# Early load of the first attention-output block for the MLA output projection, with the SBUF budget of the latent phase rearranged to make room

A Trainium2 kernel in Tile, reviewed for correctness before it was run.

## The reference

~~~python
import math
import jax, jax.numpy as jnp
from jax import lax
import numpy as np
D_MODEL = 1024
BATCH = 1
SEQ = 1024
DEPTH = 2
CHUNK = 64
Q_BLOCK = 128
N_MIXERS = 2
N_A = (DEPTH + 1) // 2
N_B = DEPTH // 2
MLA_HEADS = 8
MLA_NOPE = 128
MLA_ROPE = 64
MLA_V = 128
MLA_Q_RANK = 384
MLA_KV_RANK = 256
MLA_IN = MLA_Q_RANK + MLA_KV_RANK + MLA_ROPE
ROPE_THETA = 10000.0
DIFF_HEADS = 8
DIFF_HEAD_DIM = 64
DIFF_V = 2 * DIFF_HEAD_DIM
DIFF_IN = 3 * DIFF_HEADS * 2 * DIFF_HEAD_DIM
D_FF = -(-8 * D_MODEL // (3 * 256)) * 256
ALPHA = (2 * DEPTH) ** 0.25
BETA = (8 * DEPTH) ** -0.25
LN_EPS = 1e-5
RMS_EPS = 1e-6
NEG_BIG = -1e30
kernel_name = "hybrid_mla_diffattn_deepnorm_encoder"
def _layernorm(x, g, b):
    x32 = x.astype(jnp.float32)
    mu = jnp.mean(x32, axis=-1, keepdims=True)
    var = jnp.mean(jnp.square(x32 - mu), axis=-1, keepdims=True)
    y = (x32 - mu) * lax.rsqrt(var + LN_EPS) * g.astype(jnp.float32) + b.astype(jnp.float32)
    return y.astype(x.dtype)
def _rmsnorm(x, g):
    x32 = x.astype(jnp.float32)
    y = x32 * lax.rsqrt(jnp.mean(jnp.square(x32), axis=-1, keepdims=True) + RMS_EPS)
    return (y * g.astype(jnp.float32)).astype(x.dtype)
def _chunk_mask(q_start, seq):
    q_idx = q_start + jnp.arange(Q_BLOCK)
    k_idx = jnp.arange(seq)
    return (k_idx[None, :] // CHUNK) <= (q_idx[:, None] // CHUNK)
def _rope_tables(seq, dtype):
    inv_freq = ROPE_THETA ** (-jnp.arange(0, MLA_ROPE, 2, dtype=jnp.float32) / MLA_ROPE)
    ang = jnp.arange(seq, dtype=jnp.float32)[:, None] * inv_freq[None, :]
    return jnp.cos(ang).astype(dtype), jnp.sin(ang).astype(dtype)
def _apply_rope(x, cos, sin):
    x1, x2 = jnp.split(x, 2, axis=-1)
    return jnp.concatenate([x1 * cos - x2 * sin, x1 * sin + x2 * cos], axis=-1)
def _to_blocks(t, n_blocks):
    b = t.shape[0]
    t = t.reshape((b, n_blocks, Q_BLOCK) + t.shape[2:])
    return jnp.moveaxis(t, 1, 0)
def _from_blocks(t):
    t = jnp.moveaxis(t, 0, 1)
    return t.reshape((t.shape[0], t.shape[1] * t.shape[2]) + t.shape[3:])
def _mla_mixer(x, w_in, g_q, g_kv, w_uq, w_ukv, w_o):
    b, s, _ = x.shape
    h = x @ w_in
    c_q, c_kv, k_rope = jnp.split(h, [MLA_Q_RANK, MLA_Q_RANK + MLA_KV_RANK], axis=-1)
    c_q = _rmsnorm(c_q, g_q)
    c_kv = _rmsnorm(c_kv, g_kv)
    q = (c_q @ w_uq).reshape(b, s, MLA_HEADS, MLA_NOPE + MLA_ROPE)
    q_nope, q_rope = q[..., :MLA_NOPE], q[..., MLA_NOPE:]
    kv = (c_kv @ w_ukv).reshape(b, s, MLA_HEADS, MLA_NOPE + MLA_V)
    k_nope, v = kv[..., :MLA_NOPE], kv[..., MLA_NOPE:]
    cos, sin = _rope_tables(s, x.dtype)
    q_rope = _apply_rope(q_rope, cos[:, None, :], sin[:, None, :])
    k_rope = _apply_rope(k_rope, cos, sin)
    scale = (MLA_NOPE + MLA_ROPE) ** -0.5
    n_blocks = s // Q_BLOCK
    def block(args):
        i, qn_b, qr_b = args
        logits = (jnp.einsum('bqhd,bkhd->bhqk', qn_b, k_nope, preferred_element_type=jnp.float32)
                  + jnp.einsum('bqhd,bkd->bhqk', qr_b, k_rope, preferred_element_type=jnp.float32))
        logits = jnp.where(_chunk_mask(i * Q_BLOCK, s), logits * scale, NEG_BIG)
        p = jax.nn.softmax(logits, axis=-1)
        o = jnp.einsum('bhqk,bkhd->bqhd', p.astype(v.dtype), v, preferred_element_type=jnp.float32)
        return o.astype(x.dtype)
    o = lax.map(block, (jnp.arange(n_blocks), _to_blocks(q_nope, n_blocks), _to_blocks(q_rope, n_blocks)))
    o = _from_blocks(o).reshape(b, s, MLA_HEADS * MLA_V)
    return o @ w_o
def _diff_mixer(x, w_in, lam_q1, lam_k1, lam_q2, lam_k2, g_sub, w_o, lambda_init):
    b, s, _ = x.shape
    qk_w = DIFF_HEADS * 2 * DIFF_HEAD_DIM
    h = x @ w_in
    q, k, v = jnp.split(h, [qk_w, 2 * qk_w], axis=-1)
    q = q.reshape(b, s, DIFF_HEADS, 2, DIFF_HEAD_DIM)
    k = k.reshape(b, s, DIFF_HEADS, 2, DIFF_HEAD_DIM)
    v = v.reshape(b, s, DIFF_HEADS, DIFF_V)
    f32 = jnp.float32
    lam = (jnp.exp(jnp.sum(lam_q1.astype(f32) * lam_k1.astype(f32)))
           - jnp.exp(jnp.sum(lam_q2.astype(f32) * lam_k2.astype(f32))) + lambda_init)
    slopes = jnp.exp2(-8.0 * jnp.arange(1, DIFF_HEADS + 1, dtype=f32) / DIFF_HEADS)
    scale = DIFF_HEAD_DIM ** -0.5
    n_blocks = s // Q_BLOCK
    k_pos = jnp.arange(s)
    def block(args):
        i, q_b = args
        q_pos = i * Q_BLOCK + jnp.arange(Q_BLOCK)
        dist = jnp.abs(q_pos[:, None] - k_pos[None, :]).astype(f32)
        logits = jnp.einsum('bqhmd,bkhmd->bmhqk', q_b, k, preferred_element_type=f32) * scale
        logits = logits - slopes[:, None, None] * dist
        logits = jnp.where(_chunk_mask(i * Q_BLOCK, s), logits, NEG_BIG)
        p = jax.nn.softmax(logits, axis=-1)
        a = p[:, 0] - lam * p[:, 1]
        o = jnp.einsum('bhqk,bkhe->bqhe', a.astype(v.dtype), v, preferred_element_type=f32)
        return o.astype(x.dtype)
    o = lax.map(block, (jnp.arange(n_blocks), _to_blocks(q, n_blocks)))
    o = _from_blocks(o)
    o = _rmsnorm(o, g_sub) * (1.0 - lambda_init)
    return o.reshape(b, s, DIFF_HEADS * DIFF_V) @ w_o
def _swiglu(x, w_gu, w_down):
    gate, up = jnp.split(x @ w_gu, 2, axis=-1)
    return (jax.nn.silu(gate) * up) @ w_down
def setup_inputs(seed: int = 0) -> dict:
    key = jax.random.key(seed)
    ks = jax.random.split(key, 24)
    n = jax.random.normal
    f = jnp.float32
    d = D_MODEL
    return {
        "x": n(ks[0], (BATCH, SEQ, d), f),
        "mla_w_in": n(ks[1], (N_A, d, MLA_IN), f) * d ** -0.5,
        "mla_g_q": 1.0 + 0.02 * n(ks[2], (N_A, MLA_Q_RANK), f),
        "mla_g_kv": 1.0 + 0.02 * n(ks[3], (N_A, MLA_KV_RANK), f),
        "mla_w_uq": n(ks[4], (N_A, MLA_Q_RANK, MLA_HEADS * (MLA_NOPE + MLA_ROPE)), f) * MLA_Q_RANK ** -0.5,
        "mla_w_ukv": n(ks[5], (N_A, MLA_KV_RANK, MLA_HEADS * (MLA_NOPE + MLA_V)), f) * MLA_KV_RANK ** -0.5,
        "mla_w_o": n(ks[6], (N_A, MLA_HEADS * MLA_V, d), f) * (MLA_HEADS * MLA_V) ** -0.5 * BETA,
        "diff_w_in": n(ks[7], (N_B, d, DIFF_IN), f) * d ** -0.5,
        "diff_lam_q1": 0.1 * n(ks[8], (N_B, DIFF_HEAD_DIM), f),
        "diff_lam_k1": 0.1 * n(ks[9], (N_B, DIFF_HEAD_DIM), f),
        "diff_lam_q2": 0.1 * n(ks[10], (N_B, DIFF_HEAD_DIM), f),
        "diff_lam_k2": 0.1 * n(ks[11], (N_B, DIFF_HEAD_DIM), f),
        "diff_g_sub": 1.0 + 0.02 * n(ks[12], (N_B, DIFF_V), f),
        "diff_w_o": n(ks[13], (N_B, DIFF_HEADS * DIFF_V, d), f) * (DIFF_HEADS * DIFF_V) ** -0.5 * BETA,
        "ln_mix_g": 1.0 + 0.02 * n(ks[14], (DEPTH, d), f),
        "ln_mix_b": 0.02 * n(ks[15], (DEPTH, d), f),
        "ffn_w_gu": n(ks[16], (DEPTH, d, 2 * D_FF), f) * d ** -0.5,
        "ffn_w_down": n(ks[17], (DEPTH, D_FF, d), f) * D_FF ** -0.5 * BETA,
        "ln_ffn_g": 1.0 + 0.02 * n(ks[18], (DEPTH, d), f),
        "ln_ffn_b": 0.02 * n(ks[19], (DEPTH, d), f),
    }
def reference(x, mla_w_in, mla_g_q, mla_g_kv, mla_w_uq, mla_w_ukv, mla_w_o,
              diff_w_in, diff_lam_q1, diff_lam_k1, diff_lam_q2, diff_lam_k2, diff_g_sub, diff_w_o,
              ln_mix_g, ln_mix_b, ffn_w_gu, ffn_w_down, ln_ffn_g, ln_ffn_b):
    h = x
    for i in range(DEPTH):
        j = i // N_MIXERS
        if i % N_MIXERS == 0:
            mix = _mla_mixer(h, mla_w_in[j], mla_g_q[j], mla_g_kv[j], mla_w_uq[j], mla_w_ukv[j], mla_w_o[j])
        else:
            lambda_init = 0.8 - 0.6 * math.exp(-0.3 * i)
            mix = _diff_mixer(h, diff_w_in[j], diff_lam_q1[j], diff_lam_k1[j], diff_lam_q2[j], diff_lam_k2[j],
                              diff_g_sub[j], diff_w_o[j], lambda_init)
        h = _layernorm(ALPHA * h + mix, ln_mix_g[i], ln_mix_b[i])
        h = _layernorm(ALPHA * h + _swiglu(h, ffn_w_gu[i], ffn_w_down[i]), ln_ffn_g[i], ln_ffn_b[i])
    return h
_drawn_inputs = setup_inputs
def setup_inputs(seed=0):
    import zlib
    import numpy as np
    out = dict(_drawn_inputs(seed))
    spreads = {}
    factors = {'mla_g_q': 8.0, 'mla_g_kv': 8.0, 'diff_lam_k1': 8.0, 'diff_lam_q2': 8.0, 'diff_g_sub': 8.0}
    for name, (base, spread) in spreads.items():
        noise = np.random.default_rng([zlib.crc32(name.encode()), seed]).standard_normal(out[name].shape)
        drawn = base * np.exp(spread * noise) if base else spread * noise
        out[name] = __import__('jax').numpy.asarray(drawn.astype(out[name].dtype))
    for name, factor in factors.items():
        out[name] = (out[name] * factor).astype(out[name].dtype)
    return out
~~~

## The kernel before

This version passed the check below.

Parts that the change does not touch are left out, as marked.

~~~python
import itertools
import math
from contextlib import ExitStack
import concourse.bass as bass
import concourse.tile as tile
from concourse import mybir
from concourse._compat import with_exitstack
F32 = mybir.dt.float32
F32R = mybir.dt.float32r
AF = mybir.ActivationFunctionType
ALU = mybir.AluOpType
PSUM = bass.MemoryType.PSUM
DRAM = bass.MemoryType.DRAM
P = 128
S = 1024
D = 1024
NTB = S // P
KD = D // P
H = 8
RQ = 384
RKV = 256
NQ = RQ // P
NKV = RKV // P
ROPE = 64
DFF = 2816
NFF = DFF // P
ALPHA = 4.0 ** 0.25
LN_EPS = 1e-5
RMS_EPS = 1e-6
MLA_SCALE = float(192.0 ** -0.5)
LAMBDA_INIT = 0.8 - 0.6 * math.exp(-0.3)
BIGF = 3.0e38
PS_BUFS = (4, 2, 2)
PS_BUFS_A = (2, 3, 3)
PS_BUFS_B = (3, 2, 2, 1)
LAST_ORDER = (6, 7, 4, 5, 2, 3, 0, 1)
# ... lines 37 to 69 left out
):
    nc = tc.nc
    V, A, G, T = nc.vector, nc.scalar, nc.gpsimd, nc.tensor
    cp = ctx.enter_context(tc.tile_pool(name="cp", bufs=1))
    sp = ctx.enter_context(tc.tile_pool(name="sp", bufs=8))
    ident = cp.tile([P, P], F32, tag="ident", name="ident")
    ones = cp.tile([P, P], F32, tag="ones", name="ones")
    cst = cp.tile([P, 48], F32, tag="cst", name="cst")
    edge = ctx.enter_context(tc.tile_pool(name="edge", bufs=1, side="right"))
    late = edge.tile([P, 504], F32, tag="edge", name="edge")
    wp = ctx.enter_context(tc.tile_pool(name="wp", bufs=3))
    big = ctx.enter_context(tc.tile_pool(name="big", bufs=5))
    ps, ps_bufs, ps_stack = None, None, None
    def banks(name, bufs):
# ... lines 84 to 87 left out
        ps = ps_stack.enter_context(tc.tile_pool(name=name, bufs=1, space=PSUM, reuse_waits="tile"))
    banks("ps0", PS_BUFS_A)
    dr = ctx.enter_context(tc.tile_pool(name="dr", bufs=1, space=DRAM))
# ... lines 91 to 97 left out
    def big_tile(name, dt=F32R):
        return big.tile([P, 2, 1024], dt, tag="big", name=name)
    def ps_s(name):
        return ps.tile([P, 512], F32, tag="s", bufs=ps_bufs[0], name=name)
    def ps_m(name):
        return ps.tile([P, 512], F32, tag="m", bufs=ps_bufs[1], name=name)
    def ps_t(name):
        return ps.tile([P, 512], F32, tag="t", bufs=ps_bufs[2], name=name)
    def ps_o(name):
        return ps.tile([P, 512], F32, tag="o", bufs=ps_bufs[3], name=name) if len(ps_bufs) > 3 else ps_m(name)
# ... lines 108 to 111 left out
    def small(name, n=1):
        return sp.tile([P, 2], F32, tag="small", name=name, bufs=22)[:, :n]
    newest = {}
    def load_w(src, cols, name, hi=None, lo=None, eng=None, raw=None, after=()):
        if raw is None:
            raw = wp.tile([P, 1024], F32, tag="wr", bufs=2, name=f"r_{name}")
        nc.sync.dma_start(raw[:, :cols], src)
        if hi is None:
            hi = wp.tile([P, 1024], F32R, tag="wh", name=f"h_{name}")
            lo = wp.tile([P, 1024], F32R, tag="wl", name=f"l_{name}")
        i = A.copy(hi[:, :cols], raw[:, :cols])
        j = (eng or G).tensor_tensor(lo[:, :cols], raw[:, :cols], f32(hi[:, :cols]), ALU.subtract)
        for k, key in zip((i, j), after):
            behind(k.ins, newest[key])
        return hi, lo
    def load_pairs(src, name):
        raw = wp.tile([P, 1024], F32, tag="wr", bufs=2, name=f"r_{name}")
        nc.sync.dma_start(raw, src)
        rows = []
        for i, tag in enumerate(("wh", "wl")):
            t = wp.tile([P, 2, 2, 256], F32R, tag=tag, name=f"{tag[1]}_{name}")
# ... lines 133 to 145 left out
    def bcast_row(pool, src, n, name, tag, eng=None):
        t = pool.tile([P, n], F32, tag=tag, name=name, bufs=1)
        (eng or nc.gpsimd).dma_start(t, src.partition_broadcast(P))
        return t
    def behind(i, j):
        tc.add_manual_dep(
# ... lines 152 to 154 left out
        )
    def layer_norm(z, sums, junk, y, g, b, name, dst):
        nmu = small(f"nmu_{name}", 2)
        V.tensor_scalar(nmu[:, 0:1], sums[:, 0:1], sums[:, 1:2], -1.0 / (32 * D), ALU.add, ALU.mult)
        V.tensor_scalar(nmu[:, 1:2], sums[:, 0:1], sums[:, 1:2], -1.0 / D, ALU.add, ALU.mult)
        ssq = small(f"ssq_{name}", 2)
        squares = [
            A.activation(
                junk[i], z[:, i * 512:(i + 1) * 512], AF.Square,
                bias=nmu[:, 0:1], scale=1.0 / 32, accum_out=ssq[:, i:i + 1],
            )
# ... lines 166 to 173 left out
        nc.sync.dma_start(dst, y)
        return squares[0].ins, centred.ins
    def to_xT(y, xT, tb, name, where):
        hf, c = tb // 4, (tb % 4) * P
# ... lines 178 to 186 left out
    def new_xT(pool, name):
        t = {
            (p, hf): pool.tile([P, KD, 512], F32R, tag=f"xT{p}{hf}", name=f"xT{p}{hf}_{name}")
# ... lines 190 to 192 left out
    def softmax_block(lp, q_pass, s_bias, i, scale, name):
# ... lines 194 to 196 left out
        l = lp.tile([P, 1024], F32, tag="l", name=f"l_{name}")
# ... lines 198 to 207 left out
        sm = small(f"sm_{name}")
        newest["exp"] = A.activation(l[:, :n], l[:, :n], AF.Exp, bias=mx, scale=-1.0, accum_out=sm).ins
        r = small(f"r_{name}")
        V.reciprocal(r, sm)
        return l, r
    def transpose_block(ptp, pts, l, i, name):
        qc = (i % 2) * P
        for jq in range(i // 4 + 1):
# ... lines 216 to 220 left out
            for jp in range(2 * jq, 2 * jq + (nj + 1) // 2):
                n = min(2, i + 1 - 2 * jp)
                if i % 2 == 0:
                    pts[jp] = ptp.tile([P, 2, 2, 256], F32R, tag="pt", name=f"pt_{name}_{jp}")
                src = pt[:, (jp % 2) * 256:(jp % 2) * 256 + n * P].rearrange("p (j q) -> p j q", j=n)
                hv, lv = (pts[jp][:, a, :n, qc:qc + P] for a in range(2))
                newest["hi"] = A.copy(hv, src).ins
                newest["lo"] = V.tensor_tensor(lv, src, f32(hv), ALU.subtract).ins
    def pv_group(pts, g, v_of, name):
        po = ps_o(f"o_{name}").rearrange("p (a q) -> p a q", a=2)
# ... lines 231 to 238 left out
    def attention(score, turn, mix, fill, la, hp):
        blocks = [(h, i) for h in range(H - 1) for i in range(NTB)] + [(H - 1, i) for i in LAST_ORDER]
        for fn in fill.get(-1, ()):
            fn()
# ... lines 243 to 246 left out
                mix(blocks[b - 1][0], blocks[b - 1][1] // 2)
            if b + la < len(blocks):
                with tc.high_priority(hp[0]):
                    score(*blocks[b + la])
            with tc.high_priority(hp[1]):
                turn(h, i)
            for fn in fill.get(b, ()):
                fn()
        mix(blocks[-1][0], blocks[-1][1] // 2)
    def out_proj(side, w_o, o_dram, x_src, x_dst, lng, lnb, xo):
        with tc.tile_pool(name="op0", bufs=2, side=side, reuse_waits="tile") as pool:
            g = bcast_row(pool, lng, D, "mg0", "g")
            b = bcast_row(pool, lnb, D, "mb0", "b")
            wo = []
            for h in range(H):
                dst = ()
                if h in (0, 1, 2, 3, 7):
                    t = big_tile(f"wo0_{h}")
                    dst = (t[:, 0], t[:, 1])
                elif h == 6:
                    t = pool.tile([P, 2, D], F32R, tag=f"wo{h}", name=f"wo0_{h}", bufs=1)
                    dst = (t[:, 0], t[:, 1])
                wo.append(load_w(w_o[h], 1024, f"wo0_{h}", *dst, after=("hi", "scale") if h > 5 else ()))
            prev = None
            for tb in LAST_ORDER:
                nm = f"a0_{tb}"
                of = pool.tile([P, H, P], F32, tag="of", name=f"of_{nm}", bufs=2)
                src = o_dram[tb // 2][:, :, (tb % 2) * P:(tb % 2) * P + P]
                loaded = nc.sync.dma_start(of, src.rearrange("h p q -> p h q")).ins
                ot = pool.tile([P, 2, D], F32R, tag="oh", name=f"oh_{nm}").rearrange("p a (h q) -> p a h q", h=H)
                oh, ol = ot[:, 0], ot[:, 1]
                for hs in (slice(0, 4), slice(4, 8)):
                    i = A.copy(oh[:, hs], of[:, hs])
                    j = V.tensor_tensor(ol[:, hs], of[:, hs], f32(oh[:, hs]), ALU.subtract)
                    if prev is None:
                        behind(i.ins, newest["hi"])
                        behind(j.ins, newest["lo"])
                zy = pool.tile([P, 2, D], F32, tag="zy", name=f"zy_{nm}")
                z, y = zy[:, 0], zy[:, 1]
                behind(nc.sync.dma_start(z, x_src[tb * P:(tb + 1) * P, :]).ins, loaded)
                sums = small(f"sum_{nm}", 2)
                junk = []
                for nh in range(2):
                    c = slice(nh * 512, nh * 512 + 512)
                    m = (ps_m if nh == 0 else ps_t)(f"zp_{nm}_{nh}")
                    junk.append(m)
                    mm3(m, [(oh[:, h, :], ol[:, h, :], wo[h][0][:, c], wo[h][1][:, c]) for h in range(H)])
                    V.scalar_tensor_tensor(
                        z[:, c], z[:, c], ALPHA, m, ALU.mult, ALU.add, accum_out=sums[:, nh:nh + 1]
                    )
                if tb == LAST_ORDER[-1]:
                    y = big_tile(f"y_{nm}", F32)[:, 0]
                layer_norm(z, sums, junk, y, g, b, nm, x_dst[tb * P:(tb + 1) * P, :])
                if prev is not None:
                    raw_x(prev[1], xo, prev[0], f"a0_{prev[0]}")
                prev = (tb, y)
        return lambda: raw_x(prev[1], xo, prev[0], f"a0_{prev[0]}")
    class OutProj:
        HEADS = H - 2
        def __init__(self, side, w_dr, o_dram, o_here, x_src, x_dst, scale):
            self.st = ExitStack()
            self.pool = self.st.enter_context(tc.tile_pool(name="op1", bufs=2, side=side, reuse_waits="tile"))
            self.o_dram, self.o_here, self.x_src, self.x_dst, self.scale = o_dram, o_here, x_src, x_dst, scale
            self.oh, self.z, self.sums, self.m = {}, {}, {}, {}
            def pooled(tag, name):
                return self.pool.tile([P, 2, D], F32R, tag=tag, name=name, bufs=1)
            def wo_load(h):
# ... lines 314 to 316 left out
                else:
                    wo[h] = [wp.tile([P, D], F32R, tag=f"w{p}", name=f"w{p}o1_{h}") for p in "hl"]
                    for p in range(2):
                        nc.sync.dma_start(f32(wo[h][p]), w_dr[h][:, p])
            a, b = LAST_ORDER[:2]
            wo = self.wo = {}
            self.oh_b = pooled("oh", f"oh_a1_{b}")
            for h in (3, 4, 5):
                wo[h] = pooled(f"wo{h}", f"wo1_{h}")
            of = [self.of_tile(tb) for tb in (a, b)]
            for h in (0, 1, 2):
                wo[h] = pooled(f"wo{h}", f"wo1_{h}")
            self.of(a, of[0])
            wo_load(0)
            wo_load(1)
            wo_load(2)
            self.of(b, of[1])
            wo_load(3)
            self.z_load(a)
# ... lines 336 to 340 left out
        def of_tile(self, tb):
            return self.pool.tile([P, self.HEADS, P], F32, tag="of", name=f"of_a1_{tb}")
        def of(self, tb, of):
            nm, n = f"a1_{tb}", self.HEADS
            src = self.o_dram[tb // 2][:n, :, (tb % 2) * P:(tb % 2) * P + P]
            nc.sync.dma_start(of, src.rearrange("h p q -> p h q"))
            first = tb in LAST_ORDER[:2]
            if tb == LAST_ORDER[0]:
                hl = [wp.tile([P, D], F32R, tag=f"w{p}", name=f"o{p}_{nm}") for p in "hl"]
            elif first:
                hl = [self.oh_b[:, p] for p in range(2)]
            else:
                t = big_tile(f"oh_{nm}")
                hl = [t[:, p] for p in range(2)]
            self.oh[tb] = [t.rearrange("p (h q) -> p h q", h=H) for t in hl]
            self.split(tb, slice(0, n), of)
        def z_load(self, tb):
            nm = f"a1_{tb}"
            if tb in LAST_ORDER[:2]:
                z = wp.tile([P, D], F32, tag="wr", name=f"z_{nm}", bufs=2)
                self.z[tb] = (z, z)
            else:
                zy = big_tile(f"zy_{nm}", F32)
                self.z[tb] = (zy[:, 0], zy[:, 1])
            nc.sync.dma_start(self.z[tb][0], self.x_src[tb * P:(tb + 1) * P, :])
            self.sums[tb] = small(f"sum_{nm}", 2)
        def split(self, tb, hs, o):
            oh, ol = (t[:, hs] for t in self.oh[tb])
            i = A.activation(oh, o, AF.Copy, scale=self.scale)
            j = V.scalar_tensor_tensor(ol, o, self.scale, f32(oh), ALU.mult, ALU.subtract)
            if tb in LAST_ORDER[2:4] and hs.start == 0:
                behind(i.ins, newest["hi"])
                behind(j.ins, newest["lo"])
        def product(self, tb, nh, heads, stop):
            if (tb, nh) not in self.m:
                where = ps_t if (nh and tb not in LAST_ORDER[:2]) or (tb, heads[0]) == (LAST_ORDER[1], self.HEADS) else ps_m
                self.m[tb, nh] = where(f"zp_a1_{tb}_{nh}_{heads[0]}")
            m, c = self.m[tb, nh], slice(nh * 512, nh * 512 + 512)
            oh, ol = self.oh[tb]
            start = heads[0] in (0, self.HEADS) and not (heads[0] and tb not in LAST_ORDER[:2])
            for h in heads:
                for a, w in ((oh, 0), (oh, 1), (ol, 0)):
                    T.matmul(
                        m, a[:, h, :], self.wo[h][w][:, c], start=(start and h == heads[0] and a is oh and w == 0),
                        stop=(stop and h == heads[-1] and a is ol), skip_group_check=True,
                    )
        def added(self, tb, nh, scale, last):
# ... lines 388 to 390 left out
        def early(self, tb, heads):
            for nh in range(2):
                self.product(tb, nh, heads, heads[-1] == self.HEADS - 1)
            if heads[-1] == self.HEADS - 1:
                for nh in range(2):
                    self.added(tb, nh, ALPHA, False)
                    del self.m[tb, nh]
        def late(self, tb):
            self.split(tb, slice(self.HEADS, H), self.o_here(tb))
            first = tb in LAST_ORDER[:2]
            for nh in range(2):
                self.product(tb, nh, range(self.HEADS if first else 0, H), True)
                self.added(tb, nh, 1.0 if first else ALPHA, True)
        def rest(self, lng, lnb, xo):
            gb = big_tile("gb1", F32)
            for i, src in enumerate((lng, lnb)):
                nc.gpsimd.dma_start(gb[:, i], src.partition_broadcast(P))
            prev = None
            for tb in LAST_ORDER:
                if tb not in LAST_ORDER[:2]:
                    self.of(tb, self.of_tile(tb))
                    self.z_load(tb)
                if tb != LAST_ORDER[0]:
                    self.late(tb)
                z, y = self.z[tb]
                layer_norm(z, self.sums[tb], [self.m[tb, nh] for nh in range(2)], y, gb[:, 0], gb[:, 1],
                           f"a1_{tb}", self.x_dst[tb * P:(tb + 1) * P, :])
                if prev is not None:
                    raw_x(self.z[prev][1], xo, prev, f"a1_{prev}")
                prev = tb
            self.st.close()
            return lambda: raw_x(self.z[prev][1], xo, prev, f"a1_{prev}")
    def raw_x(y, xo, tb, name):
        c = slice((tb % 4) * P, (tb % 4) * P + P)
        for kh in range(2):
# ... lines 426 to 429 left out
            if tb >= 4:
                hi, lo = (t[:, :, c] for t in xo[kh, 0])
                A.copy(hi, pv)
                V.tensor_tensor(lo, pv, f32(hi), ALU.subtract)
# ... lines 434 to 438 left out
    def new_x(pools, name):
        xo = {}
        for kh in range(2):
            xo[kh, 0] = [
                pools[0].tile([P, 4, 512], F32R, tag=f"x{p}{kh}", name=f"x{p}{kh}_{name}", bufs=1) for p in "hl"
            ]
        for tag, pool, keys in (("ra", pools[1], ((1, 0), (1, 1))), ("rb", pools[2], ((0, 0), (0, 1)))):
            for kh, th in keys:
                xo["r", kh, th] = pool.tile([P, 4, 512], F32, tag=tag, name=f"xr{kh}{th}_{name}", bufs=2)
# ... lines 448 to 452 left out
    def op_unit(src, eng, name, tags=("wh", "wl"), pool=None):
# ... lines 454 to 456 left out
        t = where.tile([P, 2, 512], F32R, tag=tag, name=f"op_{name}", bufs=6 if pool is where else 3)
        newest["op"] = split((t[:, 0], t[:, 1]), src, eng)
        return t
    def swap(side):
        return "left" if side == "right" else "right"
    def ffn(side, xo, xst, pending, layer, x_src, x_dst, lng, lnb, next_x):
        nm = f"f{layer}"
        h_dr = [dr.tile([7, P, 4, 512], F32, name=f"h_dr{layer}_{g}") for g in range(3)]
        xst[2].close()
        st = ExitStack()
        pool = st.enter_context(tc.tile_pool(name=f"ff{layer}", bufs=1, side=side, reuse_waits="tile"))
        pool4 = st.enter_context(tc.tile_pool(name=f"ft{layer}", bufs=1, side=swap(side), reuse_waits="tile"))
# ... lines 469 to 472 left out
        pg_dr = dr.tile([npre // 2, P, 4, 512], F32, name=f"pg_dr{layer}")
        def p1g0(n):
            t, i = (tmp[n], 2) if n in tmp and n > 1 else (pg[n // 2], 2 * (n % 2))
            return t[:, i], t[:, i + 1]
        def product(o, w, x, first):
            for k in range(4):
                kc = slice(k * P, (k + 1) * P)
# ... lines 480 to 489 left out
        def load_pre(n, eng):
            if n % 2 == 0:
                pg[n // 2] = big_tile(f"pg{layer}_{n}", F32).rearrange("p a (b c) -> p (a b) c", b=2)
            t = wp.tile([P, 2, 512], F32, tag="wr", name=f"gp{layer}_{n}", bufs=2)
# ... lines 494 to 497 left out
        def prepare(n, pr):
# ... lines 499 to 513 left out
            if pr == "7":
                s3 = wp.tile([P, 2, 512], F32, tag="wr", name=f"s3_{layer}_{n}", bufs=2)[:, 0]
# ... lines 516 to 570 left out
        def new_tmp(n):
# ... lines 572 to 574 left out
            tmp[n] = pool_a.tile([P, 4, 512], F32, tag="ra", name=f"tmp{layer}_{n}", bufs=2)
# ... lines 576 to 618 left out
        for key, where in (("t2", pool), ("t1", pool), ("b22", pool), ("t3", pool), ("t4", pool4)):
            xs[key] = [
                where.tile([P, 4, 512], F32R, tag=f"{key}{p}", name=f"{key}{p}_{nm}") for p in "hl"
# ... lines 622 to 665 left out
        pool = st.enter_context(tc.tile_pool(name=f"fd{layer}", bufs=1, side=side, reuse_waits="tile"))
        stx = ExitStack()
        poolh = stx.enter_context(tc.tile_pool(name=f"fh{layer}", bufs=2, side=swap(side), reuse_waits="tile"))
        poolx = stx.enter_context(tc.tile_pool(name=f"fx{layer}", bufs=1, side=swap(side), reuse_waits="tile"))
# ... lines 670 to 673 left out
        tt = {
            j: poolx.tile([P, 2, 512], F32, tag=f"tt{j}", name=f"tt{layer}_{j}")
# ... lines 676 to 683 left out
        def from_h(s, name, tags=tags):
            for gi, (j0, j1) in enumerate(groups):
                r = poolh.tile([P, 4, 512], F32, tag="rawh", name=f"rh{layer}_{name}_{gi}")
# ... lines 687 to 728 left out
        def t4():
            for j, r in enumerate(w_block(1, lo_half, "t4")):
# ... lines 731 to 738 left out
                t = poolx.tile([P, 2, 512], F32R, tag=f"tt{j}", name=f"wt4{layer}_{j}")
# ... lines 740 to 742 left out
                yield t
        def step(o, h, w, tb, first, last, after=None):
            c = slice(tb * P, (tb + 1) * P)
            for a, b_ in ((0, 0), (0, 1), (1, 0)):
# ... lines 747 to 752 left out
            return i
        def whole(o, hs, ws, first, together=1):
            held = []
            for j, (h, w) in enumerate(zip(hs, ws)):
# ... lines 757 to 765 left out
        def added(half, cs, o, tb, acc=None, scale=1.0):
# ... lines 767 to 770 left out
            ).ins)
        def finish(tb, junk, y=None):
            y = z[tb] if y is None else y
            return layer_norm(z[tb], sums[tb], junk, y, g, b, f"{nm}_{tb}", x_dst[tb * P:(tb + 1) * P, :])
# ... lines 775 to 779 left out
        for tb in range(4):
            z[tb] = pool.tile([P, D], F32, tag="zd", name=f"z{layer}_{tb}", bufs=4)
# ... lines 782 to 791 left out
        for tb in range(4, 8):
            z[tb] = pool.tile([P, D], F32, tag="zu", name=f"z{layer}_{tb}", bufs=4)
        g = bcast_row(pool, lng, D, f"fg{layer}", "g")
        b = bcast_row(pool, lnb, D, f"fb{layer}", "b")
        in_order.append(True)
        hs = from_h(3, "5")
        hs = itertools.chain([next(hs)], hs)
        for tb in (4, 5, 6, 7, 0, 1, 2, 3):
            load_down(z[tb], x_src[tb * P:(tb + 1) * P, :])
            sums[tb] = small(f"fs{layer}_{tb}", 2)
        adds = [(t, a) for t in range(4) for a in ((0, hi_half), (1, hi_half), (1, lo_half))]
        def among(hs):
            for j, h in enumerate(hs):
                low = newest["op"][1]
                for t, (half, cs) in adds[:2]:
                    added(half, cs, x4[t], t, None, ALPHA)
                    if j:
                        behind(banks_read[-1], low)
                del adds[:2]
                yield h
# ... lines 812 to 830 left out
        new, rest, normed = None, [], []
        if next_x is None:
            hs, ws = [], []
            for h, w in zip(from_h(2, "4"), t4()):
                hs.append(h)
                ws.append(w)
                for t in range(4 if len(hs) < 3 else 2):
                    i = step(y4[t], h, w, t, False, len(hs) == 11)
            stx.close()
            for t in range(2, 4):
                for j in range(2, 11):
                    i = step(y4[t], hs[j], ws[j], t, False, j == 10, i)
            ys = [big_tile(f"y_{nm}_{i}", F32) for i in range(2)]
            order = []
            def on_v(i):
                if order:
                    behind(i.ins, order[-1])
                order.append(i.ins)
            y = [ys[t // 2][:, t % 2] for t in range(4)]
            nmu, rs = ([small(f"{k}_{nm}_{t}") for t in range(4)] for k in ("nmu", "rs"))
            nm2, ssq = ([small(f"{k}_{nm}_{t}", 2) for t in range(4)] for k in ("nm2", "ssq"))
            between = [small(f"bt_{nm}_{t}", 2) for t in range(4)]
            def squares(t, k, junk, after=None):
                half = (lo_half, hi_half)[k]
                c = slice(k, k + 1)
                on_v(V.tensor_scalar(nm2[t][:, c], sums[t][:, c], sums[t][:, c], -1.0 / (32 * D), ALU.add, ALU.mult))
                i = A.activation(
                    junk, z[t][:, half], AF.Square, bias=nm2[t][:, c], scale=1.0 / 32, accum_out=ssq[t][:, c],
                ).ins
                if after is not None:
                    behind(i, after)
            def add(t):
                on_v(V.scalar_tensor_tensor(
# ... lines 864 to 870 left out
            def centred(t, k=None):
                c = slice(0, D) if k is None else (lo_half, hi_half)[k]
                on_v(V.scalar_tensor_tensor(y[t][:, c], z[t][:, c], nmu[t], g[:, c], ALU.add, ALU.mult))
            def scale(t):
                e = between[t][:, 1:2]
                ve = small(f"ve_{nm}_{t}")
                on_v(V.tensor_scalar(ve, ssq[t][:, 0:1], e, LN_EPS, ALU.add, ALU.add))
                G.tensor_tensor(rs[t], ve, mhalf[:, 0:1], ALU.pow)
            def done(t, cuts=(0, D)):
                for c in map(slice, cuts, cuts[1:]):
                    on_v(V.scalar_tensor_tensor(y[t][:, c], y[t][:, c], rs[t], b[:, c], ALU.mult, ALU.add))
                    nc.sync.dma_start(x_dst[t * P:(t + 1) * P, c], y[t][:, c])
            for t in range(4):
                squares(t, 1, ps_s(f"q{layer}_{t}"), newest["t4"][0])
# ... lines 885 to 901 left out
        else:
            gb = big_tile(f"gb_{nm}", F32)
            for i, src in enumerate((lng, lnb)):
                nc.gpsimd.dma_start(gb[:, i], src.partition_broadcast(P))
            whole(y4, from_h(2, "4", ("o",)), t4(), False)
            stx.close()
            new = next_x()
            with tc.high_priority(60):
                for t in range(4, 8):
                    to_xT(z[t], new, t, f"{nm}_{t}", (ps_s, ps_s))
            yb = [big_tile(f"y_{nm}_{i}", F32) for i in range(2)]
            junk = wp.tile([P, 2, 512], F32, tag="wr", name=f"junk_{nm}", bufs=2)
            for t in range(4):
# ... lines 915 to 919 left out
            for t in range(4):
                y = yb[t // 2][:, t % 2]
                normed.append(layer_norm(
                    y, sums[t], [junk[:, 0], junk[:, 1]], y, gb[:, 0], gb[:, 1], f"{nm}_{t}",
                    x_dst[t * P:(t + 1) * P, :],
                ))
                rest.append(lambda t=t, y=y: to_xT(y, new, t, f"{nm}_{t}", (ps_t, ps_s)))
        st.close()
        return new, rest, normed
    spin(8, "spin0")
    o_dr = [[dr.tile([H, P, 256], F32, name=f"o_dr{l}_{g}") for g in range(4)] for l in range(2)]
    zero_dr = dr.tile([P, 512], F32, name="zero_dr")
    wo_dr = [dr.tile([P, 2, D], F32, name=f"wo_dr{h}") for h in range(H)]
    xs_dr = [dr.tile([S, D], F32, name=f"xs_dr{l}") for l in range(3)]
    lat4 = [[big_tile(f"c{p}{hf}").rearrange("p a (b t) -> p (a b) t", b=2) for hf in range(2)] for p in range(2)]
    ast = ExitStack()
    krp = ast.enter_context(tc.tile_pool(name="krp", bufs=1))
    lat2 = [big_tile("ck_hi"), krp.tile([P, 2, S], F32R, tag="cklo", name="ck_lo")]
    kr1, kr2 = lat2[0][:, 1], lat2[1][:, 1]
    ba, cos, sin = (krp.tile([P, S], F32, tag=t, name=t) for t in ("ba", "cos", "sin"))
    def lat(p, k, t0, n):
        if k < 4:
            return lat4[p][t0 // 512][:, k, t0 % 512:t0 % 512 + n]
        return lat2[p][:, 0, t0:t0 + n]
    with tc.tile_pool(name="a0", bufs=2, side="right") as pool:
        xs, win = {}, []
        def load_x(tb, i=0, n=1):
            if tb not in xs:
                xs[tb] = (
                    pool.tile([P, D], F32R, tag="xh", name=f"xh{tb}", bufs=3),
                    pool.tile([P, D], F32R, tag="xl", name=f"xl{tb}", bufs=3),
                    pool.tile([P, D], F32, tag="x", name=f"x_{tb}", bufs=3),
# ... lines 952 to 957 left out
        def load_w_in(k):
            hi = pool.tile([P, 704], F32R, tag=f"wih{k}", name=f"wih{k}", bufs=1)
            lo = pool.tile([P, 704], F32R, tag=f"wil{k}", name=f"wil{k}", bufs=1)
            raw = pool.tile([P, 704], F32, tag="wraw", name=f"wraw{k}", bufs=5)
# ... lines 962 to 978 left out
        kt = pool.tile([P, NTB, P], F32, tag="kt", name="kt", bufs=1)
# ... lines 980 to 985 left out
                for tb, (hq, hk) in zip(tbs, ms):
                    xh, xl, _ = xs[tb]
                    for lh, w, st, sp_ in (
                        (xh, wh, k == 0, False), (xh, wl, False, False), (xl, wh, False, k == KD - 1)
                    ):
                        T.matmul(hq[:, :384], lh[:, kc], w[:, 0:384], start=st, stop=sp_)
                        T.matmul(hk[:, :320], lh[:, kc], w[:, 384:704], start=st, stop=sp_)
            return ms
        def latents(tb, hq, hk):
            junk = pool.tile([P, 384], F32, tag="junk", name=f"junk{tb}")
            ssq = small(f"ssq{tb}", 2)
            A.activation(junk, hq[:, :384], AF.Square, accum_out=ssq[:, 0:1])
            A.activation(junk[:, :256], hk[:, :256], AF.Square, accum_out=ssq[:, 1:2])
            ve = small(f"cve{tb}", 2)
            V.tensor_scalar(ve[:, 0:1], ssq[:, 0:1], 1.0 / RQ, RMS_EPS, ALU.mult, ALU.add)
            V.tensor_scalar(ve[:, 1:2], ssq[:, 1:2], 1.0 / RKV, RMS_EPS, ALU.mult, ALU.add)
            rs = small(f"crs{tb}", 2)
            G.tensor_tensor(rs, ve, mhalf, ALU.pow)
            cn = pool.tile([P, 768], F32, tag="cn", name=f"cn{tb}")
            ra = pool.tile([P, 64], F32, tag="ra", name=f"ra{tb}")
            rb = pool.tile([P, 64], F32, tag="rb", name=f"rb{tb}")
# ... lines 1007 to 1038 left out
    nlam = cst[:, 24:25]
    lv = [late[:, 64 * i:64 * i + 64] for i in range(4)]
    dots = late[:, 256:258]
    def load_late():
        nc.sync.dma_start(gs, g_sub)
# ... lines 1044 to 1053 left out
    with ast as st:
        pool = st.enter_context(tc.tile_pool(name="a1", bufs=2, reuse_waits="tile"))
        vp = st.enter_context(tc.tile_pool(name="a1v", bufs=12, side="right", reuse_waits="tile"))
        lp = st.enter_context(tc.tile_pool(name="a1l", bufs=4, side="right", reuse_waits="tile"))
        ptp = st.enter_context(tc.tile_pool(name="a1p", bufs=5, side="right", reuse_waits="tile"))
        vt, qr, qn, kn, wts, lt, pts = {}, {}, {}, {}, {}, {}, {}
        def q_rope(pr, hf):
# ... lines 1061 to 1068 left out
            ra = pool.tile([P, 512], F32, tag="qra", name=f"qra{pr}_{hf}", bufs=1)
            rb = pool.tile([P, 512], F32, tag="qrb", name=f"qrb{pr}_{hf}", bufs=1)
# ... lines 1071 to 1074 left out
            q0 = pool.tile([P, 512], F32R, tag="qr0", name=f"qr0_{pr}_{hf}", bufs=3)
            q1 = pool.tile([P, 512], F32R, tag="qr1", name=f"qr1_{pr}_{hf}", bufs=3)
# ... lines 1077 to 1082 left out
        def values(pr, tb):
# ... lines 1084 to 1090 left out
            vh = vp.tile([P, 256], F32R, tag="vh", name=f"vh{pr}_{tb}")
            vl = vp.tile([P, 256], F32R, tag="vl", name=f"vl{pr}_{tb}")
# ... lines 1093 to 1095 left out
        def q_nope(h, hf):
# ... lines 1097 to 1103 left out
            qh = pool.tile([P, 512], F32R, tag="qh", name=f"qh{h}_{hf}", bufs=3)
            ql = pool.tile([P, 512], F32R, tag="ql", name=f"ql{h}_{hf}", bufs=3)
# ... lines 1106 to 1108 left out
        def k_nope(h, hf):
            wh, wl = wts["h", h]
            if hf == 0:
                kn[h] = tuple(pool.tile([P, S], F32R, tag=f"kn{p}", name=f"kn{p}_{h}") for p in range(2))
# ... lines 1113 to 1123 left out
        def score_a(h, i):
# ... lines 1125 to 1131 left out
            n = (i + 1) * P
            newest["scale"] = G.tensor_scalar(l[:, :n], l[:, :n], r, 1.0, ALU.mult, ALU.mult).ins
            lt[h, i] = l
        def turn_a(h, i):
            transpose_block(ptp, pts.setdefault((h, i // 2), {}), lt.pop((h, i)), i, f"a{h}_{i}")
        def mix_a(h, g):
            hc = slice((h % 2) * P, (h % 2) * P + P)
            po = pv_group(pts.pop((h, g)), g, lambda j: tuple(v[:, hc] for v in vt[h // 2, j]), f"a{h}_{g}")
            ob = vp.tile([P, 256], F32, tag="ob", name=f"ob{h}_{g}", bufs=2)
            V.tensor_reduce(ob, po.rearrange("p a q -> p q a"), mybir.AxisListType.X, ALU.add)
            nc.sync.dma_start(o_dr[0][g][h], ob)
        fill = {}
        def at(slot, fn, *args):
# ... lines 1145 to 1164 left out
            at(b + (7 if h < H - 1 else 5), k_nope, h, 1)
        at(8 * H - 20, split_wo, H - 1)
        at(10, load_late)
        at(12, make_late)
        def store_zeros():
            t = wp.tile([P, 1024], F32R, tag="wl", name="zeros")
            A.copy(t[:, :512], ba[:, :512])
            nc.sync.dma_start(zero_dr, f32(t[:, :512]))
        at(14, store_zeros)
        attention(score_a, turn_a, mix_a, fill, 2, (0, 0))
    banks("ps2", PS_BUFS)
    def x_pools(name, side):
        stacks = [ExitStack() for _ in range(3)]
        pools = [
            x.enter_context(tc.tile_pool(name=f"{n}{name}", bufs=1, side=side, reuse_waits="tile"))
            for x, n in zip(stacks, ("xo", "xa", "xb"))
        ]
        return new_x(pools, name), stacks + [pools[1]]
    xst, wts = ExitStack(), {}
    def next_x():
        pool = xst.enter_context(tc.tile_pool(name="xp0", bufs=1, side="right", reuse_waits="tile"))
        wts["v", 0] = [w for kh in range(2) for w in load_pairs(w_b_v[0, kh], f"wbv0_{kh}")]
        return new_xT(pool, "f0")
    xo, stacks = x_pools("m0", "right")
    pending = out_proj("left", w_o_a, o_dr[0], x, xs_dr[0], ln_mix_g[0], ln_mix_b[0], xo)
    xT, rest, normed = ffn("left", xo, stacks, pending, 0, xs_dr[0], xs_dr[1], ln_ffn_g[0], ln_ffn_b[0], next_x)
    banks("ps3", PS_BUFS_B)
    with ExitStack() as st:
        lp = st.enter_context(tc.tile_pool(name="b1l", bufs=5, reuse_waits="tile"))
        pool = st.enter_context(tc.tile_pool(name="b1", bufs=2, reuse_waits="tile"))
        ptp = st.enter_context(tc.tile_pool(name="b1p", bufs=4, reuse_waits="tile"))
        bb = pool.tile([P, S], F32, tag="bb", name="bb", bufs=1)
        nc.sync.dma_start(bb, c_bias_b)
        vt, lt, pts, sqs, q_slot = {}, {}, {}, {}, {}
# ... lines 1199 to 1202 left out
        q_lo = [qt[1][:, 1]] + [pool.tile([P, S], F32R, tag=f"ql{j}", name=f"ql{j}", bufs=1) for j in range(2)]
# ... lines 1204 to 1207 left out
        def values_b(pr, tb):
            if ("v", pr) not in wts:
                wts["v", pr] = [
                    w for kh in range(2) for w in load_pairs(w_b_v[pr, kh], f"wbv{pr}_{kh}")
# ... lines 1212 to 1220 left out
            vh = pool.tile([P, 256], F32R, tag="vh", name=f"bvh{pr}_{tb}", bufs=10)
            vl = pool.tile([P, 256], F32R, tag="vl", name=f"bvl{pr}_{tb}", bufs=10)
            t = late[:, :256]
            i = V.tensor_reduce(t, m.rearrange("p a c -> p c a"), mybir.AxisListType.X, ALU.add)
            A.copy(vh, t)
            G.tensor_tensor(vl, t, f32(vh), ALU.subtract)
            vt[pr, tb] = (vh, vl)
            return i.ins
        def proj_b(h, which, hf):
            if (which, h) not in wts:
                wts[which, h] = load_w(w_b_qk[h, which], 1024, f"wb{h}_{which}")
            wh, wl = wts[which, h]
# ... lines 1233 to 1281 left out
        def norm_b(h, g0=0, g1=4):
            t = lp.tile([P, S], F32, tag="l", name=f"sq{h}_{g0}")
# ... lines 1284 to 1287 left out
        def norm_b2(h, g0=0, g1=4):
# ... lines 1289 to 1298 left out
            if h < H - 2:
                for g in range(g0, g1):
                    nc.sync.dma_start(o_dr[1][g][h], o_rows(h, g))
        fill = {}
        def at(slot, fn, *args):
# ... lines 1304 to 1307 left out
        def first_values():
            for tb in range(4, 8):
                out_of_banks = values_b(0, tb)
                if tb < 7:
                    for i in normed[tb - 3]:
                        behind(i, out_of_banks)
        at(-1, first_values)
        at(-1, rest[0])
# ... lines 1316 to 1359 left out
def kernel(**inputs):
# ... lines 1361 to 1429 left out
    for name, v in arrays.items():
        v = cc(v)
        dram[f"in_{name}"] = v
        args.append(nc.dram_tensor(f"in_{name}", v.shape, mybir.dt.from_np(v.dtype), kind="ExternalInput").ap())
    args.append(nc.dram_tensor("out_0_dram", (S, D), F32, kind="ExternalOutput").ap())
# ... lines 1435 to 1439 left out
~~~

## The change

The output projection of the first layer used to begin by fetching its first block of attention output from DRAM, so it waited for a DMA right after attention. The change issues that one load from inside the attention loop, as soon as the heads it needs have been stored, into a tile whose pool outlives attention and is closed after the projection. To make room, the discarded output of the squares in `latents` goes to the persistent tile `late` instead of a double-buffered tile of its own.

~~~diff
--- before.py
+++ after.py
@@ -252,9 +252,12 @@
                 turn(h, i)
             for fn in fill.get(b, ()):
                 fn()
         mix(blocks[-1][0], blocks[-1][1] // 2)
-    def out_proj(side, w_o, o_dram, x_src, x_dst, lng, lnb, xo):
+    def of_load(of, o_dram, tb):
+        src = o_dram[tb // 2][:, :, (tb % 2) * P:(tb % 2) * P + P]
+        return nc.sync.dma_start(of, src.rearrange("h p q -> p h q")).ins
+    def out_proj(side, w_o, o_dram, x_src, x_dst, lng, lnb, xo, first):
         with tc.tile_pool(name="op0", bufs=2, side=side, reuse_waits="tile") as pool:
             g = bcast_row(pool, lng, D, "mg0", "g")
             b = bcast_row(pool, lnb, D, "mb0", "b")
             wo = []
@@ -269,11 +272,12 @@
                 wo.append(load_w(w_o[h], 1024, f"wo0_{h}", *dst, after=("hi", "scale") if h > 5 else ()))
             prev = None
             for tb in LAST_ORDER:
                 nm = f"a0_{tb}"
-                of = pool.tile([P, H, P], F32, tag="of", name=f"of_{nm}", bufs=2)
-                src = o_dram[tb // 2][:, :, (tb % 2) * P:(tb % 2) * P + P]
-                loaded = nc.sync.dma_start(of, src.rearrange("h p q -> p h q")).ins
+                of, loaded = first, None
+                if prev is not None:
+                    of = pool.tile([P, H, P], F32, tag="of", name=f"of_{nm}", bufs=2)
+                    loaded = of_load(of, o_dram, tb)
                 ot = pool.tile([P, 2, D], F32R, tag="oh", name=f"oh_{nm}").rearrange("p a (h q) -> p a h q", h=H)
                 oh, ol = ot[:, 0], ot[:, 1]
                 for hs in (slice(0, 4), slice(4, 8)):
                     i = A.copy(oh[:, hs], of[:, hs])
@@ -282,9 +286,11 @@
                         behind(i.ins, newest["hi"])
                         behind(j.ins, newest["lo"])
                 zy = pool.tile([P, 2, D], F32, tag="zy", name=f"zy_{nm}")
                 z, y = zy[:, 0], zy[:, 1]
-                behind(nc.sync.dma_start(z, x_src[tb * P:(tb + 1) * P, :]).ins, loaded)
+                i = nc.sync.dma_start(z, x_src[tb * P:(tb + 1) * P, :]).ins
+                if loaded is not None:
+                    behind(i, loaded)
                 sums = small(f"sum_{nm}", 2)
                 junk = []
                 for nh in range(2):
                     c = slice(nh * 512, nh * 512 + 512)
@@ -931,8 +937,10 @@
     zero_dr = dr.tile([P, 512], F32, name="zero_dr")
     wo_dr = [dr.tile([P, 2, D], F32, name=f"wo_dr{h}") for h in range(H)]
     xs_dr = [dr.tile([S, D], F32, name=f"xs_dr{l}") for l in range(3)]
     lat4 = [[big_tile(f"c{p}{hf}").rearrange("p a (b t) -> p (a b) t", b=2) for hf in range(2)] for p in range(2)]
+    fst = ExitStack()
+    firstp = fst.enter_context(tc.tile_pool(name="of0", bufs=1, reuse_waits="tile"))
     ast = ExitStack()
     krp = ast.enter_context(tc.tile_pool(name="krp", bufs=1))
     lat2 = [big_tile("ck_hi"), krp.tile([P, 2, S], F32R, tag="cklo", name="ck_lo")]
     kr1, kr2 = lat2[0][:, 1], lat2[1][:, 1]
@@ -991,9 +999,9 @@
                         T.matmul(hq[:, :384], lh[:, kc], w[:, 0:384], start=st, stop=sp_)
                         T.matmul(hk[:, :320], lh[:, kc], w[:, 384:704], start=st, stop=sp_)
             return ms
         def latents(tb, hq, hk):
-            junk = pool.tile([P, 384], F32, tag="junk", name=f"junk{tb}")
+            junk = late[:, :384]
             ssq = small(f"ssq{tb}", 2)
             A.activation(junk, hq[:, :384], AF.Square, accum_out=ssq[:, 0:1])
             A.activation(junk[:, :256], hk[:, :256], AF.Square, accum_out=ssq[:, 1:2])
             ve = small(f"cve{tb}", 2)
@@ -1170,8 +1178,10 @@
             t = wp.tile([P, 1024], F32R, tag="wl", name="zeros")
             A.copy(t[:, :512], ba[:, :512])
             nc.sync.dma_start(zero_dr, f32(t[:, :512]))
         at(14, store_zeros)
+        first_of = firstp.tile([P, H, P], F32, tag="of", name="of_first")
+        at(8 * H - 5, of_load, first_of, o_dr[0], LAST_ORDER[0])
         attention(score_a, turn_a, mix_a, fill, 2, (0, 0))
     banks("ps2", PS_BUFS)
     def x_pools(name, side):
         stacks = [ExitStack() for _ in range(3)]
@@ -1185,9 +1195,11 @@
         pool = xst.enter_context(tc.tile_pool(name="xp0", bufs=1, side="right", reuse_waits="tile"))
         wts["v", 0] = [w for kh in range(2) for w in load_pairs(w_b_v[0, kh], f"wbv0_{kh}")]
         return new_xT(pool, "f0")
     xo, stacks = x_pools("m0", "right")
-    pending = out_proj("left", w_o_a, o_dr[0], x, xs_dr[0], ln_mix_g[0], ln_mix_b[0], xo)
+    pending = out_proj("left", w_o_a, o_dr[0], x, xs_dr[0], ln_mix_g[0], ln_mix_b[0], xo,
+                       first_of)
+    fst.close()
     xT, rest, normed = ffn("left", xo, stacks, pending, 0, xs_dr[0], xs_dr[1], ln_ffn_g[0], ln_ffn_b[0], next_x)
     banks("ps3", PS_BUFS_B)
     with ExitStack() as st:
         lp = st.enter_context(tc.tile_pool(name="b1l", bufs=5, reuse_waits="tile"))
~~~

## The check

The check is the build for the chip, then a run in the instruction-level simulator with its race detector on. The run must end, and the outputs must be finite and agree with the reference within bounds. The ways it can end:

A. it passes
B. a data race: two accesses to the same memory (SBUF, PSUM or DRAM) that nothing orders, a PSUM bank conflict among them
C. a semaphore race: a wait that different increments can meet, or an increment or clear that is not ordered with a wait and can change what the wait sees
D. deadlock or hang: instructions wait on each other for ever, whether the build finds the cycle, the simulator stops, or the run times out
E. NaN or inf turns up in an output or on the way
F. wrong values: finite, but they differ from the reference by more than the check allows
G. a read of memory that was never written or still holds another tile's data, or an access out of bounds
H. the build refuses the kernel: no space, an operand or instruction that the hardware rules do not allow, or a check of the builder such as low-precision accumulation
I. the chip stops the program with an error

## The review, before the run

**Order of the early read against its producers.** `at(8 * H - 5, of_load, first_of, o_dr[0], LAST_ORDER[0])` runs at the end of trip 59. It reads `o_dr[0][3][:, :, 0:128]` for all eight heads.
- Blocks 56 to 63 are head 7 in the order 6, 7, 4, 5, 2, 3, 0, 1. `mix(blocks[b - 1][0], blocks[b - 1][1] // 2)` runs when a new pair begins, so group 3 of head 7 is mixed at b = 58.
- Heads 0 to 6 were mixed by b = 56. All eight stores `nc.sync.dma_start(o_dr[0][g][h], ob)` therefore precede the load in program order, and the DRAM tile's dependency makes it wait for their completion.
- Slot 57 or earlier would read an unwritten slab; 59 is late enough. The condition in front of `mix` is left out of the listing, but its arguments and the closing `mix(blocks[-1]...)` leave little other reading.

**Life of `first_of`.** It has one writer, the DMA, and two sets of readers: `A.copy(oh[:, hs], of[:, hs])` and the subtraction on V.
- Its pool `of0` is opened before `krp` on the same default side. `ast` closes first, `op0` opens and closes above it, then `fst.close()` runs. That is last in, first out.
- The `ff0` pool then reuses those bytes, and its tile-level waits cover the readers. `pending` keeps a `big` tile, not this one.

**Space, per partition.** The previous version's second attention phase shows what fits above the persistent pools.
- That phase: `b1l` 20480, visible `b1` 32768 (`bb`, two `ql`, ten each of `bvh` and `bvl`), `b1p` 16384 and the four xT tiles 65536. That makes 135168 bytes.
- Latent phase now: `krp` 20480, `of0` 4096, x tiles 36864, `wih`/`wil` 45056, `wraw` 14080, `kt` 4096, `cn` 6144, `ra`/`rb` 1024. That makes 131840.
- First attention: `krp` 20480, `of0` 4096, `a1` 45056, `a1v` 26624, `a1l` 16384, `a1p` 20480. That makes 133120, the tightest phase, with 2048 to spare.
- Projection: `op0` 57344, x pools 65536, `of0` 4096. That makes 126976.

All fit unless a hidden tile exceeds the margin. The feed-forward phase opens after `fst.close()` and is unchanged.

**`late` as scratch.** `junk = late[:, :384]` lies within 504 columns.
- Both squares write it on ScalarE and nobody reads it; only `accum_out` matters. The two writes already overlapped in the old tile.
- The visible users of `late` come afterwards: `lv` and `dots` are filled through `load_late` at slot 10 and `make_late` at slot 12, and `values_b` uses columns 0 to 255 in the next layer. These are accesses to one tile, so the write-after-write from ScalarE to the DMA is tracked.
- A live value kept in `late` before the latent phase would be overwritten, but no visible line puts one there.

**Loss of an ordering edge.** For the first block `loaded` is None, so its `z` load is no longer behind an `of` load. That edge only shaped the sync queue. `z` reads the kernel input `x`, and the reuse of attention memory by `zy` is still ordered by tile waits. Scheduling follows dependencies, so an earlier `z` cannot precede what it waits for.

**Slots.** The `of` tag keeps two buffers for seven loads, one fewer than before. `zy` and `oh` still have two, and the manual edges on the first block's copies and subtractions still point back to finished attention work. No new cycle is visible.

**Shapes and numerics.** `of_load` uses the same source slice, rearrangement and [P, H, P] destination. Copies, products and sums are the same, and no PSUM tile or accumulation flag changes.

The place that deserves the least trust is the SBUF margin in the first attention phase, followed by the assumption that `late` is empty during `latents`.

Chances: A 88%, B 2%, C 1%, D 3%, E 0.5%, F 1%, G 1.5%, H 2.5%, I 0.5%.

Forecast: A.

## The result

The version passed the check.

## An earlier try

An earlier version of this change was refused by the build:

~~~text
ValueError: Not enough space for pool "a0" with 110.25 kb per partition, max_allocated=0 in MemoryType.SB. There was 108 kb per partition left
  Pool allocated at kernel.py:952
  line 1448, in kernel: trunk(tc, *args)
~~~

From that version to this one:

~~~diff
--- before.py
+++ after.py
@@ -994,19 +994,19 @@
                 for tb, (hq, hk) in zip(tbs, ms):
                     xh, xl, _ = xs[tb]
                     for lh, w, st, sp_ in (
                         (xh, wh, k == 0, False), (xh, wl, False, False), (xl, wh, False, k == KD - 1)
                     ):
                         T.matmul(hq[:, :384], lh[:, kc], w[:, 0:384], start=st, stop=sp_)
                         T.matmul(hk[:, :320], lh[:, kc], w[:, 384:704], start=st, stop=sp_)
             return ms
         def latents(tb, hq, hk):
-            junk = pool.tile([P, 384], F32, tag="junk", name=f"junk{tb}")
+            junk = late[:, :384]
             ssq = small(f"ssq{tb}", 2)
             A.activation(junk, hq[:, :384], AF.Square, accum_out=ssq[:, 0:1])
             A.activation(junk[:, :256], hk[:, :256], AF.Square, accum_out=ssq[:, 1:2])
             ve = small(f"cve{tb}", 2)
             V.tensor_scalar(ve[:, 0:1], ssq[:, 0:1], 1.0 / RQ, RMS_EPS, ALU.mult, ALU.add)
             V.tensor_scalar(ve[:, 1:2], ssq[:, 1:2], 1.0 / RKV, RMS_EPS, ALU.mult, ALU.add)
             rs = small(f"crs{tb}", 2)
             G.tensor_tensor(rs, ve, mhalf, ALU.pow)
             cn = pool.tile([P, 768], F32, tag="cn", name=f"cn{tb}")
~~~

## Which parts matter

Each of these was run through the same check:

- the change without its part at lines 273 to 275 (from `of = pool.tile([P, H, P], F32, tag="of", name=f"of_{nm}", bufs=2)`) of the kernel before: passed the check

## Why

**Space.** The earlier try decides this part. With `of0` in place and `junk` still a pool tile, the build stopped with "Not enough space for pool "a0" with 110.25 kb per partition" and "There was 108 kb per partition left". The tag "junk" held 384 × 4 bytes in two buffers, which is 3 KiB. Taking it out leaves 107.25 KiB against 108, so the latent phase fits with 0.75 KiB (768 bytes) to spare. `junk = late[:, :384]` is the only line that differs between the refusal and the pass. Keeping half of the old tag, one buffer of 1.5 KiB, would still have needed 108.75 KiB (not run).

**The scratch in `late`.** `late` has 504 columns and the squares write at most 384 of them. Only `accum_out` is read afterwards. In the listing, the other uses of `late` come later: `lv` and `dots` are tied to `at(10, load_late)` and `at(12, make_late)` inside attention, and `values_b` belongs to the next layer. They all access one tracked tile, so a later DMA into it waits for the ScalarE write. A value placed in `late` before `latents` and needed after it would be lost. The passing outputs give no sign of one.

**The early read of DRAM.** `at(8 * H - 5, of_load, first_of, o_dr[0], LAST_ORDER[0])` names slot 59. Blocks 56 and 57 are head 7 at i = 6 and 7. By `mix(blocks[b - 1][0], blocks[b - 1][1] // 2)`, group 3 of head 7 is mixed at b = 58, and the same group of head 6 at b = 56. The eight stores `nc.sync.dma_start(o_dr[0][g][h], ob)` that fill this slab thus come earlier in program order, and the dependency on `o_dr` makes the load wait. At slot 57 the load would stand before head 7's store and would read head 7's part of the slab before anything had written it (not run). The condition in front of `mix` is left out of the listing, so the count rests on its arguments and on the pass.

**Life of `first_of`.** `firstp` is entered before `ast`, and `fst.close()` comes after `out_proj` returns. The tile therefore survives the end of attention, and the pools close last in, first out. Had `first_of` come from the `a1` pool, `ast` would have closed that pool before `A.copy(oh[:, hs], of[:, hs])` in program order (not run).

**The consuming side.** With the part at lines 273 to 275 left out, the loop fetches its own first block again and `first_of` has no reader. That run passed, so the check finds no harm in the early load, the pool and the scratch by themselves. The complete version passed as well, so reading `first_of` in the first trip gives accepted values.

**The dropped edge.** For the first block `loaded` is None, and its `z` load loses the `behind` edge. `z` comes from the kernel input `x`, so that edge carried no data.

**Not settled.** No run varies the slot or the closing point of `fst`, and the one other place tried for the scratch, a tag of its own in `a0`, was refused for space. The exact margin of the first attention phase is unknown because part of its code is left out.

## On a chip

The early load reads DRAM that earlier `nc.sync` DMAs wrote, and the Trainium skill's page on DMA bandwidth and descriptors says that a shared queue does not order such a pair and only the full completion count does. The simulator pass speaks for the wait that the tracked dependency produces, but no chip run is shown. Whether the early load saves time is also not shown.

## The review in hindsight

The forecast was right. The deciding steps were the block count that puts head 7's group 3 at b = 58, before slot 59, and the last in, first out order of `of0`, `ast` and `op0`.

The flaw lies in the space table. The review called first attention "the tightest phase, with 2048 to spare" and put the latent phase at 131840 bytes. Its limit of 135168 matches the tool exactly: 108 KiB plus 24 KiB for `krp` and `of0`. The tool's figures, however, put the latent phase at 107.25 + 24 KiB, which is 134400 bytes with 768 to spare. The missing 2560 bytes lie in lines left out or in padding, so the sum itself is no fault, and the review did add "All fit unless a hidden tile exceeds the margin".

Still, the ranking of phases was stated as a result although it had been worked out from visible tiles alone. By the same sums the earlier try, with 3072 bytes more, comes to 134912 and would have been cleared, while the build refused it.

## What to carry to other kernels

When a tile is made to live longer, add its bytes to every phase it now spans and compare each phase with the space left; here one phase was 2.25 KiB over until a 3 KiB scratch tag moved. A margin got by taking the visible tiles from a known limit is an upper bound, so do not rank phases by it. When a DRAM read is moved earlier, count out the trip of the last store into the slab it reads, and check that the read also waits for that store's completion, since the skill's DMA page says that sharing a queue with the store does not order the two.
